# A change to a kernel

A Trainium2 kernel in Tile. Each change is traced through the code before it is run; then its result is given, and at the end why.

## The inputs

From the reference program:

~~~python
D_MODEL = 1024
BATCH = 1
SEQ = 256
DEPTH = 2
N_A_LAYERS = DEPTH // 2
N_B_LAYERS = DEPTH - N_A_LAYERS
A_CHUNK = 128
A_GROUPS = 8
A_WIDTH = 2 * D_MODEL
A_GROUP_DIM = A_WIDTH // A_GROUPS
B_HEADS = 16
B_HEAD_DIM = D_MODEL // B_HEADS
B_BLOCK = 256
B_TOPK = 3
B_QCHUNK = 32
N_EXPERTS = 64
TOP_K = 8
N_GROUPS = 8
TOPK_GROUPS = 4
EXPERT_DIM = 256
SHARED_DIM = 256
ROUTED_SCALE = 2.5
MOE_ROW_BLOCK = 128
RMS_EPS = 1e-6
LN_EPS = 1e-5
NEG_INF = -1e30
DEPTH_2 = 4
N_MIXERS = 3
BLOCK = 128
ROPE_THETA = 10000.0
NORM_EPS = 1e-6
A_HEADS = 8
A_HEAD_DIM = D_MODEL // (2 * A_HEADS)
A_V_DIM = 2 * A_HEAD_DIM
A_IN = 4 * A_HEADS * A_HEAD_DIM + A_HEADS * A_V_DIM
B_HEAD_DIM_2 = D_MODEL // B_HEADS
B_IN = 3 * B_HEADS * B_HEAD_DIM_2
C_HEADS = 16
C_KV_HEADS = 2
C_GROUP = C_HEADS // C_KV_HEADS
C_HEAD_DIM = 64
WINDOW = 128
C_IN = (C_HEADS + 2 * C_KV_HEADS) * C_HEAD_DIM
ROPE_DIM = 64
FFN_HIDDEN = -(-8 * D_MODEL // (3 * 256)) * 256
N_A = (DEPTH_2 + 2) // 3
def setup_inputs(seed=0):
    out = dict(first_inputs(seed))
    for name, value in second_inputs(seed + 1).items():
        if name != "x":
            out[name + "_2"] = value
    return out
def setup_inputs(seed=0):
    import zlib
    import numpy as np
    out = dict(_drawn_inputs(seed))
    spreads = {}
    factors = {'norm_mix': 6.261,
     'a_b_in': 4.754,
     'a_ln_g': 8.0,
     'a_ln_b': 8.0,
     'a_b_s': 5.034,
     'kv_norm': 8.0,
     'kv_ada_b': 2.694,
     'c_sinks_2': 4.524,
     'norm_ffn': 5.451,
     'moe_bias': 4.111}
    for name, (base, spread) in spreads.items():
        noise = np.random.default_rng([zlib.crc32(name.encode()), seed]).standard_normal(out[name].shape)
        drawn = base * np.exp(spread * noise) if base else spread * noise
        out[name] = __import__('jax').numpy.asarray(drawn.astype(out[name].dtype))
    for name, factor in factors.items():
        out[name] = (out[name] * factor).astype(out[name].dtype)
    return out
~~~

## The kernel

This version passes the check below. Parts that the changes do not touch are left out, as marked.

~~~python
import math
from contextlib import ExitStack
import concourse.bass as bass
import concourse.tile as tile
from concourse import mybir
from numpy import float32 as np_f32
F32 = mybir.dt.float32
F32R = mybir.dt.float32r
BF16 = mybir.dt.bfloat16
I32 = mybir.dt.int32
AF = mybir.ActivationFunctionType
OP = mybir.AluOpType
AX = mybir.AxisListType
D = 1024
S = 256
NE = 64
RMS_EPS = 1e-6
# ... lines 18 to 42 stand in the diff
        self.upto = upto
        e = ctx.enter_context
        self.cst = e(tc.tile_pool(name="cst", bufs=1))
        self.ring = e(tc.tile_pool(name="ring", bufs=RINGN))
        self.sm = e(tc.tile_pool(name="sm", bufs=24))
# ... lines 48 to 50 left out
    def phase(self, tags, banks, small=False):
        self.stack.close()
        self.ps = self.stack.enter_context(self.tc.tile_pool(name="ps", bufs=1, space=bass.MemoryType.PSUM,
                                                             reuse_waits="tile"))
        self.banks = banks
        self.pp = self.stack.enter_context(self.tc.tile_pool(name="pp", bufs=1, reuse_waits="tile"))
        self.rp = self.stack.enter_context(self.tc.tile_pool(name="rp", bufs=1, reuse_waits="tile")) if small else None
        self.tags = tags
        self.nload = 0
    def T(self, tag, shape, dt=F32):
        return self.pp.tile([128] + list(shape), dt, name=tag, tag=tag, bufs=self.tags[tag])
    def ts(self, n, p=128, dt=F32):
        return self.sm.tile([p, n], dt, name="sm", tag="sm", padded_shape=[128, 8])
    def col(self):
        return self.colp.tile([128, 8], F32, name="col", tag="col")
    def pw(self, tag, shape=(512,)):
        return self.ps.tile([128] + list(shape), F32, name=tag, tag=tag, bufs=self.banks[tag])
    def consts(self):
        nc, c = self.nc, self.cst
        it = self.T("a1", [128], I32)
        nc.gpsimd.iota(it, pattern=[[1, 128]], base=0, channel_multiplier=-1)
        self.ident = c.tile([128, 128], F32, name="ident")
        nc.vector.tensor_scalar(self.ident, it, 0.0, None, op0=OP.is_equal)
        self.gt = c.tile([128, 128], F32, name="gt")
        nc.vector.tensor_scalar(self.gt, it, 0.0, None, op0=OP.is_gt)
        self.le = c.tile([128, 128], F32, name="le")
        nc.vector.tensor_scalar(self.le, it, 0.0, None, op0=OP.is_le)
# ... lines 78 to 91 left out
    def load(self, srcs, shape):
        srcs = srcs if isinstance(srcs, list) else [srcs]
        n = RINGN + self.tags.get("r2", 0)
        self.nload += 1
        if "r2" in self.tags and self.nload % n % 2 == 0:
            t = self.T("r2", shape)
        else:
            t = self.ring.tile([128] + list(shape), F32, name="w", tag="w")
        for j, src in enumerate(srcs):
            self.nc.sync.dma_start(t if len(srcs) == 1 else t[:, j], src)
        return t
    def parts(self, f, h, l):
        self.nc.scalar.copy(h, f)
        self.nc.vector.tensor_sub(l, f, h.bitcast(F32))
    def split(self, w):
        h = self.T("hw", list(w.shape[1:]), F32R)
        l = self.T("lw", list(w.shape[1:]), F32R)
        self.parts(w, h, l)
        return h, l
    def colload(self, src):
        t = self.col()
        self.nc.gpsimd.dma_start(t, src.rearrange("(p k) -> p k", k=8))
        return t
    def bc(self, src, n):
        return bass.AP(tensor=src.tensor, offset=src.offset, ap=[[0, 128], [1, n]])
    def row(self, tag, src, n):
        t = self.T(tag, [n])
        self.nc.gpsimd.dma_start(t, self.bc(src, n))
        return t
    def rstd(self, srcs, n, eps):
# ... lines 122 to 129 left out
        else:
            nc.vector.tensor_scalar(a, ss, eps, None, op0=OP.add)
        nc.gpsimd.tensor_tensor(r, a, self.mhalf[:, 0:1], op=OP.pow)
        return r
    def norm_row(self, x):
        r = self.rstd([x], D, RMS_EPS)
# ... lines 136 to 162 stand in the diff
        nc = self.nc
        nc.tensor.matmul(out, wa[0], xa[0], start=start, stop=False)
        nc.tensor.matmul(out, wa[0], xa[1], start=False, stop=False)
        nc.tensor.matmul(out, wa[1], xa[0], start=False, stop=stop)
    def units_of(self, w, c0, n):
        wv = w.rearrange("(p k) n -> p k n", k=8)
        kn = 2048 // n
        return [self.load(wv[:, kn * j:kn * j + kn, c0:c0 + n], [kn, n]) for j in range(8 // kn)]
    def proj_rows(self, h, units, n, tag="A"):
        ws = [self.split(u) for u in units]
        kn = 8 // len(units)
        ps = [self.pw(tag), self.pw(tag)]
        for t in range(2):
            for k in range(8):
                hw, lw = ws[k // kn]
                if len(hw.shape) == 4:
                    wk = hw[:, :, k % kn, :], lw[:, :, k % kn, :]
                    o = ps[t][:, 0:n].rearrange("p (a b) -> p a b", a=2)
                else:
                    wk = hw[:, k % kn, :], lw[:, k % kn, :]
                    o = ps[t][:, 0:n]
                self.mm3(o, (h[t][0][:, k], h[t][1][:, k]), wk, k == 0, k == 7)
        return ps
    def out_unit(self, w, u):
        return self.load(w.rearrange("(m p) n -> p m n", p=128)[:, 2 * u:2 * u + 2], [2, D])
    def acc_units(self, accs, items, first, last):
        nc = self.nc
        items = [(a, self.split(u)) for a, u in items]
        for t in range(2):
            tk = slice(t * 128, t * 128 + 128)
            for n, (a, w) in enumerate(items):
                for m in range(2):
                    st = first and n == 0 and m == 0
                    sp = last and n == len(items) - 1 and m == 1
                    for (x, y, s0, s1) in ((0, 0, st, False), (0, 1, False, False), (1, 0, False, sp)):
                        for half in range(2):
# ... lines 199 to 205 stand in the diff
        nc.scalar.dma_start(cc, self.i["c"][0].rearrange("(p k) -> p k", k=8))
        sc = self.col()
        nc.scalar.activation(sc, cc, AF.Silu)
        self.crep = self.cst.tile([128, 8, 32], F32, name="crep")
        nc.vector.tensor_copy(self.crep, sc[:, :, None].to_broadcast([128, 8, 32]))
    def ada_steps(self, w, b, n, kind, res):
        nc = self.nc
        st = {}
        def unit(half, j):
            if half == 0 and j == 0:
# ... lines 216 to 218 left out
                else:
                    st["b"] = self.T("kx", [D])
                    nc.gpsimd.dma_start(st["b"][0:1], b[None, n * D:(n + 1) * D])
                    res["v"] = self.T("gr", [D])
# ... lines 223 to 229 stand in the diff
            if j == 0:
# ... lines 231 to 237 stand in the diff
                    nc.tensor.matmul(q[hp, k:k + 1], row[:, bass.ds(k, 64, step=8)], self.sel[:, 0:1],
                                     start=True, stop=True)
                nc.vector.tensor_add(res["v"][hp], q[hp, 0:8], st["b"][hp])
            else:
                cs = slice(half * 512, half * 512 + 512)
                nc.vector.tensor_add(row[0:1], row[0:1], st["b"][0:1, cs])
                nc.tensor.matmul(q, self.sel, row, start=True, stop=True)
                nc.scalar.copy(res["v"][:, cs], q)
        return [lambda h=h, j=j: unit(h, j) for h in range(2) for j in range(2)]
    def gain(self, g, sc):
# ... lines 248 to 272 stand in the diff
                g = 4 * q + j
# ... lines 274 to 281 stand in the diff
            nc.vector.bn_aggr(mv, st[:, t])
            a, r, nm = self.ts(1), self.ts(1), self.ts(1)
            nc.vector.tensor_scalar(a, mv[:, 1:2], LN_EPS, None, op0=OP.add)
# ... lines 285 to 330 stand in the diff
        for half in range(2):
            cs = slice(512 * half, 512 * half + 512)
            y = self.T("n2", [512])
            nc.vector.tensor_mul(y, accs[t][half], g[:, cs])
            nc.vector.tensor_add(self.x[t][:, cs], self.x[t][:, cs], y)
    def swiglu_full(self, hf, wg, wu, wd, out):
# ... lines 337 to 356 stand in the diff
        rt = {}
        wr = self.T("n2", [8, NE])
# ... lines 359 to 365 stand in the diff
        sc = rp.tile([128, 2, NE], F32, name="sc", tag="sc")
        nc.scalar.activation(sc, ps[:, 0:2], AF.Sigmoid)
        ch = rp.tile([128, 2, NE], F32, name="ch", tag="ch")
        nc.vector.tensor_add(ch, sc, eb[:, None, :].to_broadcast([128, 2, NE]))
# ... lines 370 to 373 left out
        gs = rp.tile([128, 2, 8], F32, name="gs", tag="gs")
        nc.vector.tensor_add(gs.rearrange("p t g -> p (t g)"), m8[:, :, 0], m8[:, :, 1])
        gk = rp.tile([128, 2, 8], F32, name="gk", tag="gk")
# ... lines 377 to 387 left out
        nc.vector.tensor_scalar(pen, gk, 3.5, NEG, op0=OP.is_gt, op1=OP.mult)
        nc.vector.tensor_tensor(ch.rearrange("p t (g e) -> p (t g) e", g=8),
                                ch.rearrange("p t (g e) -> p (t g) e", g=8),
                                pen.rearrange("p t g -> p (t g)")[:, :, None].to_broadcast([128, 16, 8]), op=OP.add)
        msk = rp.tile([128, 2, NE], F32, name="msk", tag="msk")
        for t in range(2):
            t8 = rp.tile([128, 8], F32, name="t8", tag="t8")
# ... lines 395 to 401 stand in the diff
            nc.tensor.matmul(pc[0:NE, 1, 0:1], msk[:, t], self.ones[:, 0:1], start=t == 0, stop=t == 1)
        kr = rp.tile([NE, NE], F32, name="kr", tag="kr")
        nc.vector.scalar_tensor_tensor(kr, pc[0:NE, 0], 64.0, self.io[0:NE, 0:NE], op0=OP.mult, op1=OP.subtract)
        cc = rp.tile([NE, 1], F32, name="cc", tag="cc")
        nc.vector.tensor_copy(cc, pc[0:NE, 1, 0:1])
        kc = rp.tile([NE, 1], F32, name="kc", tag="kc")
        nc.vector.tensor_scalar(kc, cc, 64.0, self.pio[0:NE, 0:1], op0=OP.mult, op1=OP.subtract)
        cmp = rp.tile([NE, NE], F32, name="cmp", tag="cmp")
        rk = rp.tile([NE, 1], F32, name="rk", tag="rk")
# ... lines 411 to 417 stand in the diff
        rt["ids"] = ids
# ... lines 419 to 421 left out
        nc.vector.tensor_reduce(s2, wt, axis=AX.X, op=OP.add)
        nc.vector.reciprocal(s2, s2)
        for t in range(2):
# ... lines 425 to 443 stand in the diff
        pos = rp.tile([128, 2, NE], F32, name="pos", tag="pos")
        nc.vector.scalar_tensor_tensor(pos, pp[:, 0:2], 1.0, mr, op0=OP.add, op1=OP.mult)
        nc.vector.tensor_scalar(pos, pos, -1.0, None, op0=OP.add)
        rt["pos"] = pos
# ... lines 448 to 451 left out
        nc.vector.tensor_copy(rr[:, :, :, 1], wk)
        nc.vector.tensor_sub(rr[:, :, :, 2], wk, rr[:, :, :, 1].bitcast(F32))
        rt["rr"] = rr
        wo = rp.tile([128, 2, NE], F32, name="wo", tag="wo")
        for t in range(2):
# ... lines 457 to 470 stand in the diff
        px = self.ts(1)
        nc.vector.tensor_copy(px[0:NE], p2[0:NE, 0, 0:1])
# ... lines 473 to 479 stand in the diff
        nc.vector.tensor_copy(oid, p3[0:1, 0:2])
        rt["nov"], rt["oid"] = nov, oid
        return rt
    def expert_w(self, li, e):
        i = self.i
        def one(w, kk):
            src = w[li, bass.ds(e, 1)]
            return src.rearrange("o (p k) n -> p (o k) n", k=8) if kk == 8 else \
                src.rearrange("o (m p) n -> p (o m) n", p=128)
        return (lambda: self.load(one(i["moe_w_gate"], 8), [8, 256]),
                lambda: self.load(one(i["moe_w_up"], 8), [8, 256]),
# ... lines 491 to 503 stand in the diff
        P = self.T("n2", [2, S], F32R)
        for b, (r0, cap) in enumerate(groups):
            m = 128 // cap
            for t in range(2):
                nc.vector.tensor_tensor(
                    P[:, t, 128 * b:128 * b + 128].rearrange("p (m c) -> p m c", m=m),
                    self.io[:, None, 0:cap].to_broadcast([128, m, cap]),
# ... lines 511 to 517 stand in the diff
                        nc.tensor.matmul(ps[:, kk, 0:n], x[:, t, bass.ds(k + kk, 128, step=8)], P[:, t, 0:n],
                                         start=t == 0 and q == 0, stop=t == 1 and q == 1)
                nc.scalar.activation(xg[:, k + kk, 0:n], ps[:, kk, 0:n], AF.Identity,
                                     scale=gm[:, k + kk:k + kk + 1], bias=sh[:, k + kk:k + kk + 1])
        return P, xg
    def group(self, li, b, r0, cap, P, xg, y):
        nc, rt = self.nc, self.rt
# ... lines 525 to 529 left out
        wd = [f[2]() for f in w]
# ... lines 531 to 535 left out
        for j in range(m):
            js = slice(j * cap, j * cap + cap)
            nc.vector.tensor_copy(tw[js, 0:3], pa[js, 4 * j:4 * j + 3])
        nc.vector.tensor_scalar(tw[:, 0:1], tw[:, 0:1], -1.0, None, op0=OP.add)
# ... lines 540 to 546 stand in the diff
                    nc.tensor.matmul(gu[j * cap:j * cap + cap, q],
                                     xg[:, k, s0 + j * cap:s0 + j * cap + cap], ww[j][:, k],
                                     start=k == 0, stop=k == 7)
        a = self.T("a1", [256])
        nc.scalar.activation(a, gu[:, 0], AF.Silu)
        nc.vector.tensor_mul(a, a, gu[:, 1])
        pT = self.pw("C", (4, 128))
        for f in range(2):
            nc.tensor.transpose(pT[:, f], a[:, 128 * f:128 * f + 128], self.ident)
        aT = self.T("a1", [2, 128])
        nc.vector.tensor_copy(aT, pT[:, 0:2])
# ... lines 558 to 564 stand in the diff
                    nc.tensor.matmul(py[js], aT[:, f, js], wd[j][:, f, cs], start=f == 0, stop=f == 1)
            nc.scalar.activation(yh[:, cs], py, AF.Copy, scale=tw[:, 3:4])
            nc.vector.scalar_tensor_tensor(yl[:, cs], py, tw[:, 3:4], yh[:, cs].bitcast(F32),
                                           op0=OP.mult, op1=OP.subtract)
# ... lines 569 to 575 stand in the diff
                nc.vector.tensor_add(y[:, t, cs], y[:, t, cs], ps)
    def moe_consts(self):
        nc, c = self.nc, self.cst
# ... lines 579 to 584 left out
        while j < NE:
            n = j
            while n < NE and CAPS[n] == CAPS[j]:
# ... lines 588 to 629 stand in the diff
            e = nc.sync.value_load(rt["oid"][0:1, 0, bass.ds(j, 1)], min_val=0, max_val=NE - 1)
            r = nc.vector.value_load(rt["oid"][0:1, 1, bass.ds(j, 1)], min_val=0, max_val=NE - 1)
# ... lines 632 to 639 stand in the diff
        nc.vector.tensor_copy(self.ib, self.ident)
        self.mc = c.tile([128, 128], BF16, name="mc")
        nc.vector.memset(self.mc, 0.0)
        nc.gpsimd.affine_select(self.mc, self.mc, pattern=[[-1, 128]], compare_op=OP.is_ge, fill=NEG,
# ... lines 644 to 654 left out
    def rope_tables(self):
        nc, c = self.nc, self.cst
        pi = c.tile([128, 2], I32, name="posi")
# ... lines 658 to 669 left out
        for off, add in ((0.25, math.pi / 2), (0.0, 0.0)):
# ... lines 671 to 683 left out
        self.rope = c.tile([128, 2, 2, 2, 64], F32, name="rope")
# ... lines 685 to 700 left out
        ps = self.pw("C", (4, 128))
# ... lines 702 to 727 left out
    def softmax(self, c, kT, win, sm, sink=None):
# ... lines 729 to 746 left out
        n2 = nm.rearrange("p (a b) -> p a b", b=2)
# ... lines 748 to 766 left out
        ps = self.pw("C", (4, 128))
# ... lines 768 to 781 left out
    def softmax_pair(self, c, kT, vs, win, out, sink=None):
        nc = self.nc
        sm = self.T("sm", [2, 3, 128])
        su = self.softmax(c, kT, win, sm, sink)
        rs = self.ts(4)
        nc.vector.reciprocal(rs, su)
        for a in range(2):
            nc.vector.tensor_scalar(sm[:, a, 0], sm[:, a, 0], rs[:, 2 * a:2 * a + 1], None, op0=OP.mult)
            nc.vector.tensor_scalar(sm[:, a, 1:3], sm[:, a, 1:3], rs[:, 2 * a + 1:2 * a + 2], None, op0=OP.mult)
        yield
        pts = [self.pT(sm[:, a]) for a in range(2)]
        yield
        self.parts(self.pv_pair(pts, vs), *out)
    def stick_pair(self, c, kT, vs, out):
        nc = self.nc
        st, pts = [], []
# ... lines 798 to 814 left out
        for ps, fl, z, l in st:
# ... lines 816 to 829 left out
        sm = self.T("sm", [2, 3, 128])
# ... lines 831 to 844 left out
        on = self.T("a1", [2, 128])
# ... lines 846 to 856 left out
    def stages(self, cores, n):
        for _ in range(n):
            if self.coming:
                self.under.append(self.coming.pop(0)())
# ... lines 861 to 867 stand in the diff
        step = lambda n: self.stages(None, n)
        for g in range(2):
# ... lines 870 to 884 stand in the diff
    def of_chunk(o, n):
        return o[n // 2][0][:, n % 2], o[n // 2][1][:, n % 2]
    def attn_out(self, o, wo):
        accs = self.accs()
        it = [(tuple(self.of_chunk(o, 2 * u + m) for m in range(2)), self.out_unit(wo, u)) for u in range(4)]
        self.acc_units(accs, it, True, True)
        return accs
# ... lines 892 to 901 stand in the diff
                           lambda c, k, v, o: self.stick_pair(c, k, self.of_pair(v), o))
    def diff(self, h, inst, layer):
        nc, i = self.nc, self.i
        w = i["a_w_in_2"][inst]
        li = 0.8 - 0.6 * math.exp(-0.3 * layer)
# ... lines 907 to 909 left out
        pr = self.T("a1", [2, 64])
        nc.vector.tensor_tensor(pr, l4[:, :, 0], l4[:, :, 1], op=OP.mult)
        nc.vector.tensor_reduce(s, pr, axis=AX.X, op=OP.add)
# ... lines 913 to 927 left out
        ps = self.proj_rows(h, self.units_of(w, 1024, 256), 256)
# ... lines 929 to 944 left out
    def ffn(self, h, li):
# ... lines 946 to 949 left out
        accs, pend = None, []
        for u in range(nu):
            cs = slice(256 * u, 256 * u + 256)
# ... lines 953 to 955 left out
            pt = self.pw("C", (2, 2, 128))
            for t in range(2):
# ... lines 958 to 962 left out
                tk = slice(128 * t, 128 * t + 128)
# ... lines 964 to 971 left out
    def add_normed(self, accs, g, t):
        nc = self.nc
        r = self.rstd(accs[t], D, RMS_EPS)
        for half in range(2):
            cs = slice(512 * half, 512 * half + 512)
            y = self.T("n2", [512])
            nc.vector.scalar_tensor_tensor(y, accs[t][half], r, g[:, cs], op0=OP.mult, op1=OP.mult)
            nc.vector.tensor_add(self.x[t][:, cs], self.x[t][:, cs], y)
# ... lines 980 to 986 stand in the diff
            g = self.colload(ng[li, 2])
            if kind == 0:
                accs = self.diff(h, inst, li)
# ... lines 990 to 992 left out
                accs = self.window(h)
# ... lines 994 to 1000 stand in the diff
            if li < 3:
                g = self.colload(ng[li + 1, 0])
            accs = self.ffn(h, li)
            h = []
# ... lines 1005 to 1011 stand in the diff
        for t in range(2):
            self.nc.sync.dma_start(self.out[0, 128 * t:128 * t + 128], self.x[t])
    def start(self):
        self.x = [self.cst.tile([128, D], F32, name=f"x{t}") for t in range(2)]
        for t in range(2):
            self.nc.sync.dma_start(self.x[t], self.i["x"][0, 128 * t:128 * t + 128])
# ... lines 1018 to 1024 stand in the diff
        R = [[{} for _ in range(6)] for _ in range(2)]
        K = [{}, {}]
# ... lines 1027 to 1075 stand in the diff
            xn = self.norm_row(self.x[t])
            nc.vector.tensor_mul(self.x[t], xn, gf)
# ... lines 1078 to 1107 left out
~~~

## The check

Each version is built for the chip and then run in the instruction-level simulator with its race detector on. The run must end, and the outputs must be finite and agree with the reference within bounds. A version can fail by a data race, a semaphore race, a deadlock, NaN or inf, wrong values, a read of memory that it has not written, or a refusal by the build. The simulator fills memory that was never written with NaN and refuses most reads of bytes that still belong to an earlier tile. Tile gives a tile its slot at its first write; tiles of one tag take their slots in the order in which the code first writes them, while other ready work may be reordered; a deadlock over slots is found when the kernel is built.

## Change 1, to the kernel above

~~~diff
--- before.py
+++ after.py
@@ -18,25 +18,24 @@
 LN_EPS = 1e-5
 NEG = -1e30
 RINGN = 3
-GMLP_TAGS = dict(z8=2, h4=4, ob=6, kx=5, gr=1, n2=4, j=1, a1=4, ar=1, hw=3, lw=3)
+GMLP_TAGS = dict(z8=2, wT=1, uu=2, h4=4, ob=16, kx=5, gr=1, n2=5, j=1, a1=2, ar=1, hw=3, lw=3)
 MOBA_TAGS = dict(h4=8, ob=8, qz=1, kx=3, v=2, gr=1, n2=4, ro=2, sm=2, pt=4, j=1, a1=4, ar=1, hw=3, lw=3)
 TAGS2 = dict(h4=4, ob=8, qz=1, kx=4, v=2, gr=1, n2=4, ro=2, sm=2, pt=4, j=1, a1=4, hw=4, lw=4)
-MOE_TAGS = dict(a8=1, xg=2, x8=2, y8=1, kx=2, gr=2, y4=4, n2=4, a1=6, r2=5, ar=1, j=1)
-ACB = dict(A=4, B=2, C=2)
-MOEP = dict(A=4, B=2, C=2)
+MOE_TAGS = dict(a8=1, xg=2, x8=2, y8=1, kx=2, gr=1, y4=4, n2=4, a1=6, r2=5, ar=1, j=1)
+BANKS1 = dict(A=3, B=2, C=2, E=1)
+BANKS2 = dict(A=4, B=2, C=2)
+BANKSX = dict(G=2, X=2, C=1, Y=2, E=1)
 DENSE = 2
 CLASSES = [(128, 10), (64, 20), (32, 32)]
 CAPS = [S] * DENSE + [c for c, n in CLASSES for _ in range(n)]
 def place_order():
-    r, lists = DENSE, []
+    out = [((r + 0.5) / DENSE, 0, ("full", r)) for r in range(DENSE)]
+    r = DENSE
     for c, n in CLASSES:
         m = 128 // c
-        lists.append([(r + m * j, c) for j in range(n // m)])
+        out += [((j + 0.5) * m / n, m, ("part", r + m * j, c)) for j in range(n // m)]
         r += n
-    out = []
-    for j in range(max(len(x) for x in lists)):
-        out += [x[j] for x in lists if j < len(x)]
-    return out
+    return [x for _, _, x in sorted(out)]
 class Net:
     def __init__(self, ctx, tc, ins, out, taps=None, upto=None):
         self.tc, self.nc, self.i, self.out = tc, tc.nc, ins, out
@@ -136,27 +135,28 @@
         xn = self.T("kx", [D])
         self.nc.vector.tensor_scalar(xn, x, r, None, op0=OP.mult)
         return xn
-    def rows_to(self, xn, g, sh, f):
+    def rows_to(self, xn, mods, f):
         nc = self.nc
         for q in range(2):
             p = self.pw("C", (4, 128))
             for j in range(4):
                 nc.tensor.transpose(p[:, j], xn[:, bass.ds(4 * q + j, 128, step=8)], self.ident)
             ks = slice(4 * q, 4 * q + 4)
-            o = f(ks)
-            nc.vector.tensor_tensor(o, p, g[:, ks, None].to_broadcast([128, 4, 128]), op=OP.mult)
-            if sh is not None:
-                nc.vector.tensor_tensor(o, o, sh[:, ks, None].to_broadcast([128, 4, 128]), op=OP.add)
-            yield ks, o
-    def to_T(self, xn, g, sh=None):
-        hh, hl = self.T("h4", [8, 128], F32R), self.T("h4", [8, 128], F32R)
-        for ks, f in self.rows_to(xn, g, sh, lambda ks: self.T("n2", [4, 128])):
-            self.parts(f, hh[:, ks], hl[:, ks])
-        return hh, hl
+            for n, (g, sh) in enumerate(mods):
+                o = f(n, ks)
+                nc.vector.tensor_tensor(o, p, g[:, ks, None].to_broadcast([128, 4, 128]), op=OP.mult)
+                if sh is not None:
+                    nc.vector.tensor_tensor(o, o, sh[:, ks, None].to_broadcast([128, 4, 128]), op=OP.add)
+                yield n, ks, o
+    def to_T(self, xn, *mods):
+        h = [(self.T("h4", [8, 128], F32R), self.T("h4", [8, 128], F32R)) for _ in mods]
+        for n, ks, f in self.rows_to(xn, mods, lambda n, ks: self.T("n2", [4, 128])):
+            self.parts(f, h[n][0][:, ks], h[n][1][:, ks])
+        return h
     def to_full(self, xn, g, sh):
         hf = self.T("a8", [8, S])
         for t in range(2):
-            for _ in self.rows_to(xn[t], g, sh, lambda ks: hf[:, ks, 128 * t:128 * t + 128]):
+            for _ in self.rows_to(xn[t], [(g, sh)], lambda n, ks: hf[:, ks, 128 * t:128 * t + 128]):
                 pass
         return hf
     def mm3(self, out, wa, xa, start, stop):
@@ -199,7 +199,7 @@
                             nc.tensor.matmul(accs[t][half], a[m][x][:, tk],
                                              w[y][:, m, half * 512:half * 512 + 512], start=s0, stop=s1)
     def accs(self):
-        return [[self.pw("A"), self.pw("A")] for _ in range(2)]
+        return [[self.pw("A"), self.pw("A")], [self.pw("A"), self.pw("E" if "E" in self.banks else "A")]]
     def ada_init(self):
         nc = self.nc
         cc = self.col()
@@ -223,7 +223,7 @@
             c0 = n * D + half * 512
             t = self.load(w.rearrange("(p k) n -> p k n", k=8)[:, 4 * j:4 * j + 4, c0:c0 + 512], [4, 512])
             if j == 0:
-                st["ps"] = self.pw("B")
+                st["ps"] = self.pw("E")
             for g in range(4):
                 nc.tensor.matmul(st["ps"][32 * g:32 * g + 32], self.crep[:, 4 * j + g], t[:, g],
                                  start=j == 0, stop=j == 1)
@@ -231,7 +231,7 @@
                 return
             row = self.T("ar", [512])
             nc.vector.tensor_copy(row, st["ps"])
-            q = self.pw("C")
+            q = self.pw("E")
             if kind == "col":
                 hp = slice(64 * half, 64 * half + 64)
                 for k in range(8):
@@ -248,25 +248,14 @@
         r = self.col()
         self.nc.vector.scalar_tensor_tensor(r, sc, 1.0, g, op0=OP.add, op1=OP.mult)
         return r
-    def gmlp(self, h, fill):
+    def mix_weights(self):
         nc, i = self.nc, self.i
-        win = i["a_w_in"][0]
-        z = [self.T("z8", [2048]), self.T("z8", [2048])]
-        bu = self.cst.tile([128, 16], F32, name="bu")
-        nc.gpsimd.dma_start(bu, i["a_b_in"][0, 0:2048].rearrange("(m p) -> p m", p=128))
-        st = self.sm.tile([128, 2, 4, 6], F32, name="bst", tag="bst", bufs=1)
-        for q in range(4):
-            if q % 2 == 0:
-                bv = self.row("kx", i["a_b_in"][0, 2048 + 512 * q:], 1024)
-            ps = self.proj_rows(h, self.units_of(win, 2048 + 512 * q, 512), 512)
-            cs = slice(512 * q, 512 * q + 512)
-            for t in range(2):
-                nc.vector.tensor_add(z[t][:, cs], ps[t], bv[:, 512 * (q % 2):512 * (q % 2) + 512])
-                nc.scalar.activation(z[t][:, cs], z[t][:, cs], AF.Gelu_apprx_tanh)
-                nc.vector.bn_stats(st[:, t, q], z[t][:, cs])
-            fill()
-        ws, wT = self.T("kx", [8, 128]), self.T("kx", [8, 128])
+        self.wT = self.T("wT", [8, 128])
+        self.bs = self.cst.tile([128, 8], F32, name="bs")
+        ws = self.T("kx", [8, 128])
+        br = self.T("a1", [128])
         nc.gpsimd.dma_start(ws, i["a_w_s"][0].rearrange("g t s -> t g s"))
+        nc.gpsimd.dma_start(br[0:8], i["a_b_s"][0])
         for q in range(2):
             p = self.pw("C", (4, 128))
             for j in range(4):
@@ -274,8 +263,24 @@
                 nc.gpsimd.affine_select(ws[:, g], ws[:, g], pattern=[[-1, 128]], compare_op=OP.is_ge, fill=0.0,
                                         base=0, channel_multiplier=1)
                 nc.tensor.transpose(p[:, j], ws[:, g], self.ident)
-            nc.scalar.copy(wT[:, 4 * q:4 * q + 4], p)
-        bs = self.row("kx", i["a_b_s"][0, 0], 1024).rearrange("p (g t) -> p g t", g=8)
+            nc.scalar.copy(self.wT[:, 4 * q:4 * q + 4], p)
+        p = self.pw("C", (4, 128))
+        nc.tensor.transpose(p[:, 0, 0:8], br[0:8], self.ident[0:8, 0:8])
+        nc.scalar.copy(self.bs, p[:, 0, 0:8])
+    def gmlp(self, h, fill):
+        nc, i = self.nc, self.i
+        win = i["a_w_in"][0]
+        z = [self.T("z8", [2048]), self.T("z8", [2048])]
+        st = self.sm.tile([128, 2, 4, 6], F32, name="bst", tag="bst", bufs=1)
+        for q in range(4):
+            bv = self.row("n2", i["a_b_in"][0, 2048 + 512 * q:], 512)
+            ps = self.proj_rows(h, self.units_of(win, 2048 + 512 * q, 512), 512)
+            cs = slice(512 * q, 512 * q + 512)
+            for t in range(2):
+                nc.vector.tensor_add(z[t][:, cs], ps[t], bv)
+                nc.scalar.activation(z[t][:, cs], z[t][:, cs], AF.Gelu_apprx_tanh)
+                nc.vector.bn_stats(st[:, t, q], z[t][:, cs])
+            fill()
         sc = []
         for t in range(2):
             mv = self.ts(2)
@@ -285,46 +290,44 @@
             nc.gpsimd.tensor_tensor(r, a, self.mhalf[:, 0:1], op=OP.pow)
             nc.vector.tensor_scalar(nm, mv[:, 0:1], r, -1.0, op0=OP.mult, op1=OP.mult)
             sc.append((r, nm))
-        for hf in range(2):
-            cs = slice(1024 * hf, 1024 * hf + 1024)
-            lg = self.row("kx", i["a_ln_g"][0, 1024 * hf:], 1024)
-            lb = self.row("kx", i["a_ln_b"][0, 1024 * hf:], 1024)
+        y = []
+        for q in range(4):
+            cs = slice(512 * q, 512 * q + 512)
+            lg = self.row("n2", i["a_ln_g"][0, 512 * q:], 512)
+            lb = self.row("n2", i["a_ln_b"][0, 512 * q:], 512)
+            bu = self.row("n2", i["a_b_in"][0, 512 * q:], 512)
             for t in range(2):
                 nc.scalar.activation(z[t][:, cs], z[t][:, cs], AF.Identity, scale=sc[t][0], bias=sc[t][1])
                 nc.vector.tensor_mul(z[t][:, cs], z[t][:, cs], lg)
                 nc.vector.tensor_add(z[t][:, cs], z[t][:, cs], lb)
-        accs = None
-        pend = []
-        wv = win.rearrange("(p k) n -> p k n", k=8)
-        for u in range(8):
-            w = self.split(self.load(wv[:, :, 256 * u:256 * u + 256], [8, 256]))
-            yh, yl = self.T("ob", [2, S], F32R), self.T("ob", [2, S], F32R)
-            for m in range(2):
-                f = 2 * u + m
-                ps = self.pw("B", (2, S))
-                ms = slice(m * 128, m * 128 + 128)
-                for t in range(2):
-                    for k in range(8):
-                        self.mm3(ps[:, 0, 128 * t:128 * t + 128], (w[0][:, k, ms], w[1][:, k, ms]),
-                                 (h[t][0][:, k], h[t][1][:, k]), k == 0, k == 7)
-                for c in range(2):
-                    tk = slice(c * 128, c * 128 + 128)
-                    nc.tensor.matmul(ps[:, 1, tk], z[c][:, f * 128:f * 128 + 128], wT[:, u], start=True, stop=True)
-                uu, y = self.T("a1", [S]), self.T("a1", [2, 128])
-                nc.scalar.activation(uu, ps[:, 0], AF.Gelu_apprx_tanh, bias=bu[:, f:f + 1])
-                nc.vector.tensor_tensor(y, ps[:, 1].rearrange("p (c t) -> p c t", c=2),
-                                        bs[:, u, None].to_broadcast([128, 2, 128]), op=OP.add)
-                y = y.rearrange("p c t -> p (c t)")
-                nc.vector.tensor_mul(y, uu, y)
-                self.parts(y, yh[:, m], yl[:, m])
-            if accs is None:
-                accs = self.accs()
-            if len(pend) == 2 or (pend and u < 7):
-                self.acc_units(accs, [pend.pop(0)], u == 1, False)
+            ps = self.proj_rows(h, self.units_of(win, 512 * q, 512), 512)
+            y += [(self.T("ob", [2, S], F32R), self.T("ob", [2, S], F32R)) for _ in range(2)]
+            for t in range(2):
+                tk = slice(128 * t, 128 * t + 128)
+                u = self.T("uu", [512])
+                nc.vector.tensor_add(u, ps[t], bu)
+                nc.scalar.activation(u, u, AF.Gelu_apprx_tanh)
+                sv = self.pw("B", (2, 256))
+                for g in range(2):
+                    gs = slice(256 * g, 256 * g + 256)
+                    nc.tensor.matmul(sv[:, g], self.wT[:, 2 * q + g], z[t][:, 512 * q + 256 * g:512 * q + 256 * g + 256],
+                                     start=True, stop=True)
+                    nc.vector.scalar_tensor_tensor(u[:, gs], sv[:, g], self.bs[:, 2 * q + g:2 * q + g + 1], u[:, gs],
+                                                   op0=OP.add, op1=OP.mult)
+                p = self.pw("C", (2, 2, 128))
+                for g in range(2):
+                    for m in range(2):
+                        c = 256 * g + 128 * m
+                        nc.tensor.transpose(p[:, g, m], u[:, c:c + 128], self.ident)
+                for g in range(2):
+                    self.parts(p[:, g], y[2 * q + g][0][:, :, tk], y[2 * q + g][1][:, :, tk])
             fill()
-            pend.append((((yh[:, 0], yl[:, 0]), (yh[:, 1], yl[:, 1])), self.out_unit(i["a_w_out"][0], u)))
-            fill()
-        self.acc_units(accs, pend, False, True)
+        it = [(tuple((yh[:, m], yl[:, m]) for m in range(2)), self.out_unit(i["a_w_out"][0], u))
+              for u, (yh, yl) in enumerate(y)]
+        accs = self.accs()
+        self.acc_units(accs, it[0:3], True, False)
+        self.acc_units(accs, it[3:5], False, False)
+        self.acc_units(accs, it[5:8], False, True)
         return accs
     def add_gated(self, accs, g, t):
         nc = self.nc
@@ -337,20 +340,20 @@
         nc = self.nc
         a = self.T("n2", [2, S])
         for m in range(2):
-            ps = self.pw("B", (2, S))
+            ps = self.pw("G", (2, S))
             ms = slice(128 * m, 128 * m + 128)
             for q, w in enumerate((wg, wu)):
                 for k in range(8):
                     nc.tensor.matmul(ps[:, q], w[:, k, ms], hf[:, k], start=k == 0, stop=k == 7)
             nc.scalar.activation(a[:, m], ps[:, 0], AF.Silu)
             nc.vector.tensor_mul(a[:, m], a[:, m], ps[:, 1])
-        accs = self.accs()
         for t in range(2):
             for half in range(2):
+                cs = slice(512 * half, 512 * half + 512)
+                ps = self.pw("Y")
                 for m in range(2):
-                    nc.tensor.matmul(accs[t][half], a[:, m, 128 * t:128 * t + 128],
-                                     wd[:, m, 512 * half:512 * half + 512], start=m == 0, stop=m == 1)
-        out(accs)
+                    nc.tensor.matmul(ps, a[:, m, 128 * t:128 * t + 128], wd[:, m, cs], start=m == 0, stop=m == 1)
+                out(t, cs, ps)
     def route(self, hf, li):
         nc, i = self.nc, self.i
         rp = self.rp
@@ -359,7 +362,7 @@
         nc.gpsimd.dma_start(wr, i["moe_router"][li].rearrange("(p k) e -> p k e", k=8))
         eb = rp.tile([128, NE], F32, name="eb", tag="eb")
         nc.gpsimd.dma_start(eb, self.bc(i["moe_bias"][li], NE))
-        ps = self.pw("C", (8, NE))
+        ps = self.pw("X", (8, NE))
         for t in range(2):
             for k in range(8):
                 nc.tensor.matmul(ps[:, t], hf[:, k, t * 128:t * 128 + 128], wr[:, k], start=k == 0, stop=k == 7)
@@ -395,7 +398,7 @@
             nc.vector.max(t8, ch[:, t])
             nc.vector.match_replace(msk[:, t], in_to_replace=t8, in_values=ch[:, t], imm_value=-3e38)
         nc.vector.tensor_scalar(msk, msk, -2e38, None, op0=OP.is_lt)
-        pc = self.pw("C", (8, NE))
+        pc = self.pw("X", (8, NE))
         for t in range(2):
             nc.tensor.matmul(pc[:, 0], self.ones, msk[:, t], start=t == 0, stop=t == 1)
         for t in range(2):
@@ -411,7 +414,7 @@
         nc.vector.tensor_scalar(cmp, kr, kc, 0.0, op0=OP.is_gt, op1=OP.add, accum_out=rk)
         pm = rp.tile([NE, NE], F32, name="pm", tag="pm")
         nc.vector.tensor_scalar(pm, self.io[0:NE, 0:NE], rk, None, op0=OP.is_equal)
-        pi = self.pw("C", (8, NE))
+        pi = self.pw("X", (8, NE))
         nc.tensor.matmul(pi[0:1, 0], self.pio[0:NE, 0:1], pm, start=True, stop=True)
         ids = rp.tile([1, NE], I32, name="ids", tag="ids")
         nc.vector.tensor_copy(ids, pi[0:1, 0])
@@ -425,19 +428,19 @@
             nc.vector.tensor_scalar(wt[:, t], wt[:, t], s2[:, t:t + 1], 2.5, op0=OP.mult, op1=OP.mult)
         mr = rp.tile([128, 2, NE], F32, name="mr", tag="mr")
         wk = rp.tile([128, 2, NE], F32, name="wk", tag="wk")
-        pt = self.pw("C", (4, 128))
+        pt = self.pw("X", (4, 128))
         for j, src in enumerate((msk, wt)):
             for t in range(2):
                 nc.tensor.transpose(pt[0:NE, 2 * j + t], src[:, t], self.ident)
         tT = self.T("n2", [4, 128])[0:NE]
         nc.scalar.copy(tT, pt[0:NE])
-        pr = self.pw("C", (8, NE))
+        pr = self.pw("X", (8, NE))
         for j in range(4):
             nc.tensor.matmul(pr[:, j], tT[:, j], pm, start=True, stop=True)
         nc.vector.tensor_copy(mr, pr[:, 0:2])
         nc.scalar.copy(wk, pr[:, 2:4])
         rt["w"] = wk
-        pp = self.pw("C", (8, NE))
+        pp = self.pw("X", (8, NE))
         nc.tensor.matmul(pp[:, 0], self.gt, mr[:, 0], start=True, stop=True)
         nc.tensor.matmul(pp[:, 1], self.ones, mr[:, 0], start=True, stop=False)
         nc.tensor.matmul(pp[:, 1], self.gt, mr[:, 1], start=False, stop=True)
@@ -457,14 +460,14 @@
             nc.vector.tensor_tensor(wo[:, t], pos[:, t], self.caps, op=OP.is_ge)
         nc.vector.tensor_mul(wo, wo, wk)
         rt["wo"] = wo
-        po = self.pw("C", (8, NE))
+        po = self.pw("X", (8, NE))
         nc.tensor.matmul(po[0:NE, 0, 0:1], pm, cc, start=True, stop=True)
         nc.tensor.matmul(po[0:NE, 0, 1:2], pm, self.pio[0:NE, 0:1], start=True, stop=True)
         fl = rp.tile([NE, 2], F32, name="fl", tag="fl")
         nc.vector.tensor_tensor(fl[:, 0:1], po[0:NE, 0, 0:1], self.capc, op=OP.is_gt)
         idc = rp.tile([NE, 1], F32, name="idc", tag="idc")
         nc.vector.tensor_copy(idc, po[0:NE, 0, 1:2])
-        p2 = self.pw("C", (8, NE))
+        p2 = self.pw("X", (8, NE))
         nc.tensor.matmul(p2[0:NE, 0, 0:1], self.gt[0:NE, 0:NE], fl[:, 0:1], start=True, stop=True)
         nc.tensor.matmul(p2[0:1, 1, 0:1], fl[:, 0:1], self.ones[0:NE, 0:1], start=True, stop=True)
         q = rp.tile([NE, NE], F32, name="q", tag="q")
@@ -473,7 +476,7 @@
         nc.vector.tensor_scalar(q, self.io[0:NE, 0:NE], px[0:NE], fl[:, 0:1], op0=OP.is_equal, op1=OP.mult)
         nov = rp.tile([1, 2], I32, name="nov", tag="nov")
         nc.vector.tensor_copy(nov[:, 0:1], p2[0:1, 1, 0:1])
-        p3 = self.pw("C", (8, NE))
+        p3 = self.pw("X", (8, NE))
         nc.tensor.matmul(p3[0:1, 0], idc, q, start=True, stop=True)
         nc.tensor.matmul(p3[0:1, 1], self.pio[0:NE, 0:1], q, start=True, stop=True)
         oid = rp.tile([1, 2, NE], I32, name="oid", tag="oid")
@@ -491,13 +494,10 @@
                 lambda: self.load(one(i["moe_w_down"], 2), [2, 1024]))
     def rank_id(self, r):
         return self.nc.sync.value_load(self.rt["ids"][0:1, r:r + 1], min_val=0, max_val=NE - 1)
-    def add_weighted(self, accs, y, wcol):
-        nc = self.nc
-        for t in range(2):
-            for half in range(2):
-                cs = slice(512 * half, 512 * half + 512)
-                nc.vector.scalar_tensor_tensor(y[:, t, cs], accs[t][half], wcol(t), y[:, t, cs],
-                                               op0=OP.mult, op1=OP.add)
+    def add_weighted(self, y, wcol):
+        def out(t, cs, ps):
+            self.nc.vector.scalar_tensor_tensor(y[:, t, cs], ps, wcol(t), y[:, t, cs], op0=OP.mult, op1=OP.add)
+        return out
     def gather(self, groups, xh, xl, gm, sh):
         nc, rt = self.nc, self.rt
         n = len(groups) * 128
@@ -511,7 +511,7 @@
                     rt["pos"][:, t, r0:r0 + m, None].to_broadcast([128, m, cap]), op=OP.is_equal)
         xg = self.T("xg", [8, S])
         for k in range(0, 8, 2):
-            ps = self.pw("C", (2, S))
+            ps = self.pw("X", (2, S))
             for kk in range(2):
                 for t in range(2):
                     for q, x in enumerate((xh, xl)):
@@ -540,7 +540,7 @@
         nc.vector.tensor_add(tw[:, 3:4], tw[:, 1:2], tw[:, 2:3])
         pt = self.T("a1", [S], F32R)
         nc.vector.tensor_scalar(pt, self.io, tw[:, 0:1], None, op0=OP.is_equal)
-        gu = self.pw("B", (2, 256))
+        gu = self.pw("G", (2, 256))
         for q, ww in enumerate((wg, wu)):
             for k in range(8):
                 for j in range(m):
@@ -558,7 +558,7 @@
         yh, yl = self.T("y4", [1024], F32R), self.T("y4", [1024], F32R)
         for half in range(2):
             cs = slice(512 * half, 512 * half + 512)
-            py = self.pw("C")
+            py = self.pw("Y")
             for f in range(2):
                 for j in range(m):
                     js = slice(j * cap, j * cap + cap)
@@ -569,7 +569,7 @@
         for t in range(2):
             for half in range(2):
                 cs = slice(512 * half, 512 * half + 512)
-                ps = self.pw("C")
+                ps = self.pw("Y")
                 tk = slice(t * 128, t * 128 + 128)
                 nc.tensor.matmul(ps, pt[:, tk], yh[:, cs], start=True, stop=False)
                 nc.tensor.matmul(ps, pt[:, tk], yl[:, cs], start=False, stop=True)
@@ -588,42 +588,50 @@
                 n += 1
             nc.vector.memset(self.caps[:, j:n], float(CAPS[j]))
             j = n
-        p = self.pw("C", (8, NE))
+        p = self.pw("X", (8, NE))
         nc.tensor.matmul(p[0:NE, 0, 0:1], self.caps[0:1, 0:NE], self.ones[0:1, 0:1], start=True, stop=True)
         self.capc = c.tile([NE, 1], F32, name="capc")
         nc.vector.tensor_copy(self.capc, p[0:NE, 0, 0:1])
-    def moe(self, li, xn, g, sh, gate, after_route=()):
+    def moe(self, li, xn, g, sh, gate, early=(), late=()):
         nc, i = self.nc, self.i
         hf = self.to_full(xn, g, sh)
         self.rt = rt = self.route(hf, li)
         xh, xl = self.T("x8", [2, D], F32R), self.T("x8", [2, D], F32R)
         for t in range(2):
             self.parts(xn[t], xh[:, t], xl[:, t])
-        for f in after_route:
+        y = self.T("y8", [2, D])
+        for f in early:
             f()
-        y = self.T("y8", [2, D])
-        def first(accs):
-            for t in range(2):
-                for half in range(2):
-                    nc.scalar.copy(y[:, t, 512 * half:512 * half + 512], accs[t][half])
         self.swiglu_full(hf, self.load(i["sh_w_gate"][li].rearrange("(p k) n -> p k n", k=8), [8, 256]),
                          self.load(i["sh_w_up"][li].rearrange("(p k) n -> p k n", k=8), [8, 256]),
-                         self.load(i["sh_w_down"][li].rearrange("(m p) n -> p m n", p=128), [2, D]), first)
-        for r in range(DENSE):
-            w = [f() for f in self.expert_w(li, self.rank_id(r))]
-            self.swiglu_full(hf, *w, lambda accs: self.add_weighted(accs, y, lambda t: rt["w"][:, t, r:r + 1]))
+                         self.load(i["sh_w_down"][li].rearrange("(m p) n -> p m n", p=128), [2, D]),
+                         lambda t, cs, ps: nc.scalar.copy(y[:, t, cs], ps))
         order = place_order()
-        for b in range(0, len(order), 2):
-            gr = order[b:b + 2]
-            P, xg = self.gather(gr, xh, xl, g, sh)
-            for j, (r0, cap) in enumerate(gr):
-                self.group(li, j, r0, cap, P, xg, y)
-        self.overflow(li, g, sh, y)
-        for t in range(2):
-            z = self.T("kx", [D])
-            nc.vector.tensor_mul(z, y[:, t], gate["v"])
-            nc.vector.tensor_add(self.x[t], self.x[t], z)
-    def overflow(self, li, g, sh, y):
+        part = [x[1:] for x in order if x[0] == "part"]
+        late = list(late)
+        nl = len(late)
+        done = 0
+        for n, x in enumerate(order):
+            if x[0] == "full":
+                r = x[1]
+                w = [f() for f in self.expert_w(li, self.rank_id(r))]
+                self.swiglu_full(hf, *w, self.add_weighted(y, lambda t, r=r: rt["w"][:, t, r:r + 1]))
+            else:
+                if done % 2 == 0:
+                    P, xg = self.gather(part[done:done + 2], xh, xl, g, sh)
+                self.group(li, done % 2, x[1], x[2], P, xg, y)
+                done += 1
+            while late and (nl - len(late)) * len(order) < (n + 1) * nl:
+                late.pop(0)()
+            if n == len(order) // 2:
+                self.overflow(li, hf, y)
+        for t in range(2):
+            for half in range(2):
+                cs = slice(512 * half, 512 * half + 512)
+                z = self.T("n2", [512])
+                nc.vector.tensor_mul(z, y[:, t, cs], gate["v"][:, cs])
+                nc.vector.tensor_add(self.x[t][:, cs], self.x[t][:, cs], z)
+    def overflow(self, li, hf, y):
         nc, tc, rt = self.nc, self.tc, self.rt
         n = nc.values_load(rt["nov"][0:1, 0:1], min_val=0, max_val=NE)
         with tc.For_i(0, n, 1) as j:
@@ -632,8 +640,7 @@
             wc = self.ts(2)
             nc.vector.tensor_copy(wc, rt["wo"][:, :, bass.ds(r, 1)].rearrange("p t o -> p (t o)"))
             w = [f() for f in self.expert_w(li, e)]
-            hf = self.to_full([self.norm_row(x) for x in self.x], g, sh)
-            self.swiglu_full(hf, *w, lambda accs: self.add_weighted(accs, y, lambda t: wc[:, t:t + 1]))
+            self.swiglu_full(hf, *w, self.add_weighted(y, lambda t: wc[:, t:t + 1]))
     def attn_consts(self):
         nc, c = self.nc, self.cst
         self.ib = c.tile([128, 128], BF16, name="ib")
@@ -861,7 +868,7 @@
             for g in list(self.under):
                 if next(g, self) is self:
                     self.under.remove(g)
-    def attend(self, wq, q0, hq, wk, k0, hk, wv, v0, hv, wo, rope, core):
+    def attend(self, wq, q0, hq, wk, k0, hk, wv, v0, hv, wo, rope, core, fill=lambda: None):
         nc = self.nc
         o = [(self.T("ob", [2, S], F32R), self.T("ob", [2, S], F32R)) for _ in range(4)]
         self.under, self.coming = [], []
@@ -870,15 +877,18 @@
             kT = self.k_T(self.proj_rows(hk, self.units_of(wk, k0 + 512 * g, 512), 512), rope)
             if g:
                 step(2)
+            fill()
             self.q_T(self.proj_rows(hq, self.units_of(wq, q0 + 512 * g, 512), 512), rope)
             v = self.T("v", [2, 512])
             self.coming += [lambda c=c, kT=kT, v=v, n=4 * g + c: core(
                 c, kT[:, c], v[:, :, 128 * c:128 * c + 128], self.of_chunk(o, n)) for c in range(4)]
             step(1 if g == 0 else 2)
+            fill()
             ps = self.proj_rows(hv, self.units_of(wv, v0 + 512 * g, 512), 512)
             for t in range(2):
                 nc.scalar.copy(v[:, t], ps[t])
             step(1)
+            fill()
         step(9)
         return self.attn_out(o, wo)
     @staticmethod
@@ -892,10 +902,10 @@
     @staticmethod
     def of_pair(v):
         return lambda a, t: v[:, t, 64 * a:64 * a + 64]
-    def moba(self, hk, hq):
+    def moba(self, hk, hq, fill):
         i = self.i
         return self.attend(i["b_w_q"][0], 0, hq, i["kv_w_k"], 0, hk, i["kv_w_v"], 0, hk, i["b_w_o"][0], False,
-                           lambda c, k, v, o: self.softmax_pair(c, k, self.of_pair(v), False, o))
+                           lambda c, k, v, o: self.softmax_pair(c, k, self.of_pair(v), False, o), fill)
     def stick(self, h):
         w = self.i["b_w_in_2"][0]
         return self.attend(w, 0, h, w, 1024, h, w, 2048, h, self.i["b_w_out_2"][0], False,
@@ -980,7 +990,7 @@
     def second(self):
         ng = self.i["norm_gains_2"]
         g = self.colload(ng[0, 0])
-        h = [self.to_T(self.norm_row(x), g) for x in self.x]
+        h = [self.to_T(self.norm_row(x), (g, None))[0] for x in self.x]
         for li in range(4):
             kind, inst = li % 3, li // 3
             gr = self.row("gr", ng[li, 1], D)
@@ -994,7 +1004,7 @@
             h = []
             for t in range(2):
                 self.add_normed(accs, gr, t)
-                h.append(self.to_T(self.norm_row(self.x[t]), g))
+                h += self.to_T(self.norm_row(self.x[t]), (g, None))
             if self.upto == f"sa{li}":
                 return
             gr = self.row("gr", ng[li, 3], D)
@@ -1005,7 +1015,7 @@
             for t in range(2):
                 self.add_normed(accs, gr, t)
                 if li < 3:
-                    h.append(self.to_T(self.norm_row(self.x[t]), g))
+                    h += self.to_T(self.norm_row(self.x[t]), (g, None))
             if self.upto == f"sf{li}":
                 return
     def store(self):
@@ -1018,7 +1028,7 @@
     def run(self):
         nc, i = self.nc, self.i
         self.start()
-        self.phase(GMLP_TAGS, ACB)
+        self.phase(GMLP_TAGS, BANKS1)
         self.ada_init()
         self.consts()
         kinds = ["col", "col", "row", "col", "col", "row"]
@@ -1027,49 +1037,53 @@
         def steps(li, *ns):
             return [f for n in ns for f in self.ada_steps(i["ada_w"][li], i["ada_b"][li], n, kinds[n], R[li][n])]
         xn = [self.norm_row(x) for x in self.x]
+        gm = self.colload(i["norm_mix"][0])
         for f in steps(0, 1, 0):
             f()
-        todo = steps(0, 2, 4, 3)
+        self.mix_weights()
+        todo = []
         def fill():
-            if todo:
-                todo.pop(0)()
-        g = self.gain(self.colload(i["norm_mix"][0]), R[0][1]["v"])
-        h = [self.to_T(x, g, R[0][0]["v"]) for x in xn]
+            for f in todo[0:2]:
+                f()
+            del todo[0:2]
+        def rest():
+            while todo:
+                fill()
+        todo += steps(0, 2, 4, 3)
+        h = [self.to_T(x, (self.gain(gm, R[0][1]["v"]), R[0][0]["v"]))[0] for x in xn]
         accs = self.gmlp(h, fill)
-        while todo:
-            fill()
+        rest()
+        xn = []
         for t in range(2):
             self.add_gated(accs, R[0][2]["v"], t)
         if self.upto == "gmlp":
             return self.store()
-        self.phase(MOE_TAGS, MOEP, small=True)
+        self.phase(MOE_TAGS, BANKSX, small=True)
         self.moe_consts()
         xn = [self.norm_row(x) for x in self.x]
         g = self.gain(self.colload(i["norm_ffn"][0]), R[0][4]["v"])
         kv = [f for n in (1, 0) for f in self.ada_steps(i["kv_ada_w"], i["kv_ada_b"], n, "col", K[n])]
-        self.moe(0, xn, g, R[0][3]["v"], R[0][5], steps(1, 1, 0) + kv + steps(0, 5))
+        self.moe(0, xn, g, R[0][3]["v"], R[0][5], steps(1, 1, 0) + kv, steps(0, 5))
         if self.upto == "moe0":
             return self.store()
-        self.phase(MOBA_TAGS, ACB)
+        self.phase(MOBA_TAGS, BANKS1)
         self.attn_consts()
         self.attn_tiles()
-        xn = [self.norm_row(x) for x in self.x]
+        todo += steps(1, 2, 4, 3)
         gk = self.gain(self.colload(i["kv_norm"]), K[1]["v"])
         gq = self.gain(self.colload(i["norm_mix"][1]), R[1][1]["v"])
-        hk = [self.to_T(x, gk, K[0]["v"]) for x in xn]
-        hq = [self.to_T(x, gq, R[1][0]["v"]) for x in xn]
-        accs = self.moba(hk, hq)
-        for f in steps(1, 2, 4, 3):
-            f()
+        h = [self.to_T(self.norm_row(x), (gk, K[0]["v"]), (gq, R[1][0]["v"])) for x in self.x]
+        accs = self.moba([a[0] for a in h], [a[1] for a in h], fill)
+        rest()
         for t in range(2):
             self.add_gated(accs, R[1][2]["v"], t)
         if self.upto == "moba":
             return self.store()
-        self.phase(MOE_TAGS, MOEP, small=True)
+        self.phase(MOE_TAGS, BANKSX, small=True)
         xn = [self.norm_row(x) for x in self.x]
         g = self.gain(self.colload(i["norm_ffn"][1]), R[1][4]["v"])
         self.moe(1, xn, g, R[1][3]["v"], R[1][5], steps(1, 5))
-        self.phase(TAGS2, ACB)
+        self.phase(TAGS2, BANKS2)
         self.attn_tiles()
         gf = self.row("gr", i["final_norm"], D)
         for t in range(2):
~~~

### Trace

1. Hunks in order.
 - Tag tables: GMLP `ob` 6→16, `wT=1`, `uu=2`, `n2=5`, `a1=2`. MOE `gr` 2→1. `BANKS1`, `BANKS2` and `BANKSX` replace `ACB` and `MOEP`.
 - `place_order` now returns full and part entries sorted by key.
 - `rows_to`/`to_T` take several (gain, shift) pairs; `to_full` is adapted.
 - `accs` may take its fourth bank from tag E; `ada_steps` uses E for both PSUM tiles.
 - `mix_weights` is new (`wT`, `bs`). `gmlp` is rewritten token-major.
 - `swiglu_full` uses G and Y with a per-piece `out(t, cs, ps)`. `route`, `gather`, `group` and `moe_consts` are renamed to X, G, Y.
 - `moe` interleaves full experts, groups, late ada units and `overflow`, and `overflow` reuses `hf`.
 - `attend`/`moba` take `fill`; `second` and `run` are adapted.

2. PSUM totals. BANKS1 is 3+2+2+1 = 8, BANKS2 is 4+2+2 = 8, BANKSX is 2+2+1+2+1 = 8. The Trainium skill on PSUM gives 8 banks of 2 KiB per partition. Tiles `(2, 256)`, `(8, 64)` and `(4, 128)` are each 512 fp32, one bank. Every table fits exactly.

3. Names. Printed MOE code asks for X, G, Y, E and C; `pT = self.pw("C", (4, 128))` and `rows_to` use C, which exists. The line in `group` that makes `pa` is left out, so its tag is not shown. `second` runs with BANKS2, where `accs` takes A four times. No ada unit is called in that phase.

4. Can E with one slot block itself? In a half, `st["ps"]` is written at j=0 and j=1, then `nc.vector.tensor_copy(row, st["ps"])` is its last reader, and only then is `q` written. The next half's `st["ps"]` comes after `q` is read into `res["v"]`. Each first write needs only earlier work.

5. E against `accs`. GMLP has `steps(0, 2, 4, 3)`: 3 × 4 = 12 units. `fill` runs two, exactly j=0 and j=1 of one half. `gmlp` calls it 4 + 4 times, so units end at the sixth call, before `self.accs()`. MOBA has three calls per g, two g: 6 × 2 = 12, before `attn_out`. No open E group meets the accumulator.

6. `gmlp` mathematics. `self.wT[:, g]` is the transpose of `ws[:, g]`, so it holds [s, t]. `matmul(sv[:, g], wT[:, 2q+g], z[t][...256])` gives sum over s, out [t, channel]. Group width is A_GROUP_DIM = 256; for q=3, g=1, columns 1792 to 2047 and group 7. The bias: `br[0:8]` is [8, 128], transposed with `ident[0:8, 0:8]` to [128, 8], so `bs[:, group]` is a per-token column, matching the old broadcast `bs[:, u]` over t. `(sv + bs) * u` equals the old product. `u` is Gelu of projection plus `bu`, now a row along channels.

7. Two start matmuls share one `sv` bank. The second `first_mm` clears bits, not data, as the Trainium skill states in its PSUM rules; neither group accumulates further, so the g=0 half stays intact. DVE reads and PE writes of that bank are ordered by Tile.

8. Output of `gmlp`. Transposes of `u[:, c:c+128]` give [channel, token]; `p[:, g]` is [128, 2, 128] and goes to `y[2q+g][..][:, :, tk]`, also [128, 2, 128]. `tensor_sub` has one PSUM input, which is legal. Both tk halves are written for t=0,1, so every byte of the 16 `ob` tiles is written before `acc_units`. 8 groups × 2 = 16 slots, all live: exact.

9. Eight `out_unit` loads are written before their splits, with a ring of 3. Is that a slot deadlock? Loads 0 to 2 take slots and load 3 waits for `split(u0)`. That split needs a `hw`/`lw` slot (3) freed by projections already written, not load 3. `it[0:3]` splits three, `it[3:5]` two, `it[5:8]` three; each call's split slots free after the previous call's matmuls. No cycle. Start is set only on the first call's n=0, m=0, and stop only on the last.

10. `n2` in `gmlp`: per q `lg`, `lb`, `bu` are live, 3 of 5; `bv` used one. `kx`: two `xn`, `ws` and one row bias are 4 of 5. `a1`: `it` and `br`, 2 slots.

11. Space. GMLP grows by 20 (ob) + 4 (wT) + 4 (uu) + 2 (n2) KiB and loses `a1` space. The printed pieces give z8 16, wT 4, uu 4, h4 16, ob 32, kx 20, gr 4, n2 10, a1 about 0.5, ar 2, hw and lw 48, ring 24: about 180.5 KiB, plus `j` and constants. `x` is 8 KiB and the other printed constants about 8. That sits under the usable 208 KiB or so; the hidden tiles keep the total from being formed.

12. `to_T` slots. MOBA makes 4 `h4` tiles per token tile, 8 in all, equal to `h4=8`. Return values are lists: `run` indexes `[0]` or `a[0]`, `a[1]`, and `second` uses `h +=`. Shapes agree.

13. `place_order`: 2 full, 10 + 10 + 8 = 28 parts, 30 entries. Rank starts are 2, 12, 32, with 64 the end, consistent with `CAPS`. Parts are even in number, so `part[done:done + 2]` always has two, and `done % 2` matches P's block. A full expert between two groups takes another `n2` slot, leaving P alone.

14. Late units, nl=4: they run at n=0, 7, 15, 22. `overflow` follows at n=15, after unit (half 1, j=0). Does the open E accumulation survive the loop? The loop body uses only G and Y banks, and neither E, `ar`, `kx` nor `gr`. The later `start=False` matmul finds its bits still set. `gate["v"]` exists from n=0 and its second half is finished at n=22, before the final multiply.

15. `kx=2` in MOE: `xn` fills both; the last readers are the `parts` into `xh`, `xl`, before early units. A row unit's `st["b"]` then gets a slot. `gr=1` holds only the one gate per MOE phase; MOBA's gate died with its pool.

16. `overflow` reads `hf`. `a8` has one slot, but no other `a8` tile is now written in the phase, so nothing waits for the slot that `hf` holds through the full expert at key 0.75. `y` was fully written by the shared expert's four copies before any add. The lambda binds `r=r`.

17. Forecast. Riskiest is the E accumulation and P held across the dynamic loop; it closes because the body uses neither tag. Leftover doubt is hidden bank tags and the GMLP space total. Nothing printed fails, so a pass is expected.

Verdict before the run: it passes the check (chance of passing: 77 in 100).

### Result

The version passed the check.

## Why change 1 passed

A near version deadlocked:

~~~text
DeadlockException: Deadlock detected!
Tile kx_4291 (needed by I-4246, BassTileLoopBlock from kernel.py::637) is waiting for a slot of tag 'kx' (without tag= or offset=, a tile's tag is its name) of pool 'pp' (bufs=2); only 1 of that tag's slots is held (by kx_2093), but this control-flow block can't start until as many are free as its body uses.
If the tiles on a line above must be live at the same time, raise bufs= for their tag or give some of them another tag.
  line 1119, in kernel: with tile.TileContext(nc) as tc:
~~~

From that version to this one:

~~~diff
--- before.py
+++ after.py
@@ -625,5 +625,5 @@
                 late.pop(0)()
             if n == len(order) // 2:
-                self.overflow(li, g, sh, y)
+                self.overflow(li, hf, y)
         for t in range(2):
             for half in range(2):
@@ -632,5 +632,5 @@
                 nc.vector.tensor_mul(z, y[:, t, cs], gate["v"][:, cs])
                 nc.vector.tensor_add(self.x[t][:, cs], self.x[t][:, cs], z)
-    def overflow(self, li, g, sh, y):
+    def overflow(self, li, hf, y):
         nc, tc, rt = self.nc, self.tc, self.rt
         n = nc.values_load(rt["nov"][0:1, 0:1], min_val=0, max_val=NE)
@@ -641,5 +641,4 @@
             nc.vector.tensor_copy(wc, rt["wo"][:, :, bass.ds(r, 1)].rearrange("p t o -> p (t o)"))
             w = [f() for f in self.expert_w(li, e)]
-            hf = self.to_full([self.norm_row(x) for x in self.x], g, sh)
             self.swiglu_full(hf, *w, self.add_weighted(y, lambda t: wc[:, t:t + 1]))
     def attn_consts(self):
~~~

The tightest place is the dynamic loop of `overflow`, now run at `n == len(order) // 2`, n = 15 of 30. In the first `moe` call `steps(0, 5)` goes in as `late`. Its units run at n = 0, 7, 15 and 22. The row unit's `st["b"] = self.T("kx", [D])` is written at n = 0 and last read by the unit at n = 22, so across the loop it holds one of the two slots of `kx=2`.

The near version's loop body had `hf = self.to_full([self.norm_row(x) for x in self.x], g, sh)`. `norm_row` takes a `kx` tile, twice. The message gives the rule: a control-flow block cannot start until as many slots are free as its body uses. Two were needed, one was free, and the holder `kx_2093` is likely that bias tile. Its last reader comes after the loop, so the build found a deadlock and no program existed.

Here `overflow` takes `hf` and goes straight to `self.swiglu_full(hf, *w, ...)`, so the body needs no `kx` slot. No second `a8` tile is written in the phase, so the one `a8` slot, which `hf` holds across the loop, blocks nothing. The body still takes one `n2` slot, out of four. In the second call `steps(1, 5)` goes in as `early` and is finished before the loop.

On a chip. No chip run of this version is shown, and a pass in the simulator leaves that open.

The trace in hindsight. Steps 14 and 16 decided it: the body uses no `kx`, and no second `a8` tile is written. The trace did not state that `st["b"]` holds a slot across the loop, nor the block rule that makes it matter.

Step 17 is false in "the body uses neither tag": P is `self.T("n2", [2, S], F32R)` and `swiglu_full` writes `self.T("n2", [2, S])`; one further slot of four closes it.

Step 13 is not false, but its case does not put P at risk: the full entries fall at n = 6 and n = 21, after 6 and 20 parts, so between pairs, when both groups of the earlier P are done.

Step 11 is false in "a1 about 0.5": two tiles of 512 bytes make 1 KiB, so 181 KiB in place of 180.5. Its constants were a guess; step 3 left `pa` open. The pass settles both doubts for the build.

To carry over. When a dynamic loop is moved into the middle of unrolled work, list each tile written before it and still to be read in it or after it, and check that beside them every tag of which its body writes new tiles has as many slots free as those tiles use when the loop starts.
